# A change to a kernel

A Trainium2 kernel in raw Bass. Each change is traced through the code before it is run; then its result is given, and at the end why.

## The inputs

From the reference program:

~~~python
D_MODEL = 1024
BATCH = 1
SEQ = 512
DEPTH = 1
HG_HEADS = 8
HG_DK = 128
HG_DV = D_MODEL // HG_HEADS
HG_CHUNK = 64
RET_HEADS = 8
RET_DV = D_MODEL // RET_HEADS
RET_DK = RET_DV // 2
RET_CHUNK = 128
ROPE_BASE = 10000.0
EPS = 1e-6
HG_Q = HG_HEADS * HG_DK
HG_V = HG_HEADS * HG_DV
RET_Q = RET_HEADS * RET_DK
RET_V = RET_HEADS * RET_DV
SPLITS = [HG_Q, HG_Q, HG_V, HG_V, RET_Q, RET_Q, RET_V, RET_V, D_MODEL, D_MODEL]
D_IN = sum(SPLITS)
DEPTH_2 = 2
N_A_LAYERS = DEPTH_2 // 2
N_B_LAYERS = DEPTH_2 - N_A_LAYERS
CONV_WIDTH = 31
HEAD_DIM = 64
N_HEADS = D_MODEL // HEAD_DIM
N_KV_HEADS = N_HEADS // 4
GROUP = N_HEADS // N_KV_HEADS
WINDOW = 128
BLOCK = 128
N_BUCKETS = 32
MAX_DISTANCE = 128
D_FF = -(-8 * D_MODEL // (3 * 256)) * 256
NEG_INF = -1e30
_drawn_inputs = setup_inputs
def setup_inputs(seed=0):
    out = dict(first_inputs(seed))
    for name, value in second_inputs(seed + 1).items():
        if name != "x":
            out[name + "_2"] = value
    return out
def setup_inputs(seed=0):
    import zlib
    import numpy as np
    out = dict(_drawn_inputs(seed))
    spreads = {}
    factors = {'norm_g': 3.268,
     'b_ada': 3.12,
     'hg_lb_logits': 7.003,
     'hg_norm_g': 8.0,
     'ret_norm_g': 8.0,
     'conv_b_pw1_2': 3.627,
     'conv_ln_b_2': 3.868,
     'norm_kv_2': 4.274,
     'sinks_2': 8.0}
    for name, (base, spread) in spreads.items():
        noise = np.random.default_rng([zlib.crc32(name.encode()), seed]).standard_normal(out[name].shape)
        drawn = base * np.exp(spread * noise) if base else spread * noise
        out[name] = __import__('jax').numpy.asarray(drawn.astype(out[name].dtype))
    for name, factor in factors.items():
        out[name] = (out[name] * factor).astype(out[name].dtype)
    return out
~~~

## The kernel

This version passes the check below. Parts that the changes do not touch are left out, as marked.

~~~python
from contextlib import ExitStack
import numpy as np
import concourse.bass as bass
from concourse import mybir
F32 = mybir.dt.float32
F32R = mybir.dt.float32r
I32 = mybir.dt.int32
ACT = mybir.ActivationFunctionType
ALU = mybir.AluOpType
AX_X = mybir.AxisListType.X
P = 128
T = 512
D = 1024
KC = D // P
NT = T // P
# ... lines 16 to 23 left out
TAPS = 31
# ... lines 25 to 35 left out
FF_ORDER, FF_STARTS = ff_order()
FF_PAIRS = len(FF_ORDER)
FF_MIXES = sum(FF_PARTS[:MIXED_PARTS]) // 2
HALF = KC // 2
TH = T // 2
PAIRED = tuple(c + h * HALF for c in range(HALF) for h in range(2))
AH = 16
KVH = 4
HD = 64
BAND = 256
# ... lines 46 to 48 left out
DVE_CHUNKS = (0, 2, 3, 4)
POOL_CHUNK = 1
SHARED_CHUNK = 2
SHARED_AT = 29
PART_CHUNK = 4
PART_AT = 16
PE_FIRST = 4
PE_CONV = KC - PE_FIRST
POOL_TAPS_FROM = 6
POOL_TAPS = [(POOL_CHUNK, k) for k in range(TAPS)] + [(SHARED_CHUNK, k) for k in range(SHARED_AT, TAPS)]
TAP_BANKS = (0, 2, 3)
TAP_RUNS = (8, 10, 12, 12, 12, 12, 12)
def tap_schedule():
    stop = {c: {SHARED_CHUNK: SHARED_AT, PART_CHUNK: PART_AT}.get(c, TAPS) for c in DVE_CHUNKS}
    done, bank, last, order, runs, n = {c: 0 for c in DVE_CHUNKS}, {}, {}, [], [], 0
    free = list(TAP_BANKS)
    for upto in range(1, KC + 1):
        left = sum(stop[c] - done[c] for c in DVE_CHUNKS)
        run = []
        for _ in range(TAP_RUNS[upto - 1] if upto < KC else left):
            new = [c for c in DVE_CHUNKS if c < upto and c not in bank and c not in order]
# ... lines 70 to 78 left out
                free.append(bank.pop(c))
                order.append(c)
# ... lines 81 to 86 stand in the diff
SPREAD = (TAP_SETS - 1) * FOLD + T
FIRST_SETS = (PART_AT // FOLD,) + (0,) * (PE_CONV - 1)
# ... lines 89 to 107 left out
VEC = {}
# ... lines 109 to 113 left out
    VEC[_name] = _at
    _at += _n
VECS = _at
# ... lines 117 to 121 left out
class Steps:
    def __init__(self, eng, sem):
        self.eng, self.sem = eng, sem
# ... lines 125 to 130 left out
    def mark(self, ins):
        ins.then_inc(self.sem, 1)
        self.local += 1
        return self.local
    def wait(self, local=None):
        v = self.base + (self.local if local is None else local)
        self.eng.wait_ge(self.sem, v if self.i is None else self.i * self.per + v)
    def done(self, ins):
        self.mark(ins)
        self.wait()
def program(nc, weights, ada_in, xT, x_turned, vec_in, sinks_in, rel_in, ret_tab, lvl_in, eye_in, tri_in, hot_in, ident_in, taps_in,
            rel_scratch, glu_scratch, outT):
    ctx = ExitStack()
    with ctx:
        def sb(name, shape, dt=F32, where=ctx):
            return where.enter_context(nc.sbuf_tensor(name, shape, dt))
        def sem(name):
            return ctx.enter_context(nc.semaphore(name))
# ... lines 149 to 164 left out
        vec = sb("vec", [P, VECS])
        ones_r = sb("ones_r", [P, P], F32R)
        ones = ones_r[:].bitcast(F32)
        ident = sb("ident", [P, P])
        eps_col = sb("eps_col", [P, 1])
# ... lines 170 to 172 left out
        sq = sb("sq", [P, 2, T])
# ... lines 174 to 178 left out
        first = ExitStack()
# ... lines 180 to 218 left out
        first.close()
        second = ExitStack()
        sb("line_up", [P, XB_PAD], where=second)
# ... lines 222 to 227 stand in the diff
        conv_mem = ExitStack()
        packs = sb("packs", [P, PE_CONV, FOLD * TAP_SETS, GROUP], where=conv_mem)
        glu = sb("glu", [P, KC, GLU], where=conv_mem)
        tap_table = sb("tap_table", [P, PE_CONV * FOLD * TAP_SETS + GROUP], where=conv_mem)
        conv = sb("conv", [P, KC, T], where=conv_mem)
        fold = sb("fold", [P, P], where=conv_mem)
        early_mem = ExitStack()
        hot = sb("hot", [33, REACH + 1], where=early_mem)
        rel = sb("rel", [33, AH], where=early_mem)
# ... lines 237 to 242 stand in the diff
        sums = sb("sums", [P, 2, 2, 3, T], F32R, where=mix_mem)
        sum_hi, sum_lo = sums[:, :, 0], sums[:, :, 1]
        diff = sb("diff", [P, T], where=mix_mem)
        hid_top = sb("hid_top", [P, 4 * TH + 3 * 2 * TH], F32R, where=mix_mem)
        mix_mem.close()
        square_mem = ExitStack()
        sb("below_squares", [P, 3 * HALF * 2 * TH + 2 * 3 * T], where=square_mem)
        squares = sb("squares", [P, 6, T], where=square_mem)
        square_mem.close()
        attn_mem = ExitStack()
        bias = sb("bias", [P, AH, BAND], where=attn_mem)
# ... lines 254 to 268 left out
        gps = ctx.enter_context(nc.psum_tensor("gps", [P, SLOTS, T], F32))
        aps = ctx.enter_context(nc.psum_tensor("aps", [P, 4, T], F32))
# ... lines 271 to 281 left out
        product = sem("product")
        tap_added = sem("tap_added")
# ... lines 284 to 301 left out
        sq_ready = sem("sq_ready")
# ... lines 303 to 306 left out
        sum_done = sem("sum_done")
        rstd_ready = sem("rstd_ready")
# ... lines 309 to 334 left out
        glu_out = [sem(f"glu_out{m}") for m in range(PE_CONV)]
# ... lines 336 to 340 left out
        spread_in = [sem(f"spread_in{m}") for m in range(PE_CONV)]
        conv_full = sem("conv_full")
        conv_copied = sem("conv_copied")
# ... lines 344 to 350 stand in the diff
        part_added = sem("part_added")
        silu_done = sem("silu_done")
# ... lines 353 to 388 left out
        def vcol(name, c=0):
            return vec[:, VEC[name] + c:VEC[name] + c + 1]
        def vdyn(name, c):
            return vec[:, bass.ds(c + VEC[name], 1)]
# ... lines 393 to 401 left out
            size, h = P >> level, (P >> level) // 2
            return view(ap, h - 1, [[size, 2 * P // size], [2 * P + 1, 2], [0, h]])
# ... lines 404 to 409 stand in the diff
        rows_of = bass.AP(aps.ap().tensor, aps.ap().offset, [list(aps.ap().ap[0]), [T + P, NT], [1, P]])
        products = [hbuf[:, 0, :], hbuf[:, 1, :], hbuf[:, 2, :], sq[:, 0, :], sq[:, 1, :]]
# ... lines 412 to 414 left out
        EYE_BLOCK = P // 2
        RMS_MIX, RMS_FIRST, RMS_LN, RMS_FF0, RMS_ATTN, RMS_FF1, RMS_LAST = range(7)
# ... lines 417 to 423 stand in the diff
        LAST_ROWS = [(c, HALVES[0]) for c in range(KC - 2)] + [(c, slice(0, T)) for c in range(KC - 2, KC)] + [(c, HALVES[1]) for c in range(KC - 2)]
        LAST_BANKS = (gps[:, 3, 0:TH], gps[:, 0, TH:])
        X_MIX, X_CONV_IN, X_PW2, X_KV, X_Q = range(5)
        UP_SUM, UP_ROW, GATE_ROW = ((aps[:, 2, 0:TH], gps[:, 2, 0:TH]), (aps[:, 3, 0:TH], gps[:, 3, 0:TH]), (gps[:, 0, :], gps[:, 1, :]))
        UP_ROWS = (aps[:, 2:4, 0:TH], gps[:, 2:4, 0:TH])
        NORM_BANK = gps[:, 1, :]
        MIX_BANKS, BLOCK_BANKS = aps[:, 0:2, :], aps[:, 2:4, :]
        MIX_T2, MIX_T3, MIX_T1, MIX_T4 = (MIX_BANKS[:, n // 2, n % 2 * TH:(n % 2 + 1) * TH] for n in range(4))
        SQUARES = [sq[:, 0, :], sq[:, 1, :]] + [squares[:, n, :] for n in range(5)] + [hbuf[:, 0, :]]
        def staged(f):
            return gps[:, 0:2, :] if f % FF_PAIRS == 0 else aps[:, 0:2, :]
# ... lines 435 to 469 left out
        def _(sp):
# ... lines 471 to 485 left out
            sp.dma_start(sink[:], sinks_in.to_broadcast([P, AH])).then_inc(consts_in, 16)
# ... lines 487 to 532 left out
        def _(pool):
# ... lines 534 to 551 left out
            TT(lead_hi, mixed[:, 0, :], ones[:, 0:1].to_broadcast([P, T]), ALU.mult).then_inc(lead_high, 1)
# ... lines 553 to 560 left out
            def tap(i):
                c, k = POOL_TAPS[i]
                pool.wait_ge(product, i + 1)
                if i > 1:
                    pool.wait_ge(tap_added, i - 1)
                if c == SHARED_CHUNK and k == SHARED_AT:
                    pool.wait_ge(conv_done, TAPS_END.index(c) + 1)
                TT(conv[:, c, :], conv[:, c, :], products[(i - 1) % len(products)], ALU.add).then_inc(tap_added, 1)
            def taps(first, last):
                for i in range(max(first, 1), last):
                    tap(i)
            pool.wait_ge(both_ready, 1)
            for n in range(SLOTS, 2 * KC):
                w_low(START["pw1"] + n // SLOTS, n % SLOTS)
                if n >= POOL_TAPS_FROM:
                    taps(2 * (n - POOL_TAPS_FROM), 2 * (n - POOL_TAPS_FROM) + 2)
            at = 2 * (2 * KC - POOL_TAPS_FROM)
            taps(at, at + 3)
            w_low(START["pw2"], 0)
            taps(at + 3, at + 6)
            w_low(START["pw2"], 1)
            taps(at + 6, TAPS)
            total = hbuf[:, 3, :]
# ... lines 584 to 590 stand in the diff
            def lows(first, last):
                with pool.Fori(first, last) as i:
# ... lines 593 to 606 left out
            def add_squares(n, first, last):
                for m in range(first, last):
                    pool.wait_ge(sq_ready, KC * n + m + 1)
# ... lines 610 to 633 left out
        def _(act):
            own = Steps(act, act_own)
            def w_high(I, j):
                act.wait_ge(raw_in[j], I * 16 + 16)
                act.wait_ge(tile_done[j], I + 1)
                nc.scalar.copy(w_hi[:, j, :], w_raw[:, j, :]).then_inc(hi_ready[j], 1)
# ... lines 640 to 645 left out
            def tables():
                nc.scalar.preload_act_table_set(LN)
            def rms_square(n, c, src):
                if c >= 2:
                    act.wait_ge(sum_done, SUMS[n] - KC + c - 1)
                nc.scalar.activation(sq[:, c % 2, :], src, ACT.Square).then_inc(sq_ready, 1)
            def rms_finish(n, out=rstd, bank=aps[:, 0, :]):
                act.wait_ge(sum_done, SUMS[n])
                own.done(nc.scalar.activation(lnv[:], bank, ACT.Ln, bias=eps_col[:], scale=1.0 / D))
                nc.scalar.activation(out[:], lnv[:], ACT.Exp, scale=-0.5).then_inc(rstd_ready, 1)
            def gain_high(dst, c, gain):
                nc.scalar.mul(dst[:, c, :], res[:, c, :], gain(c)).then_inc(xh_ready, 1)
            act.dma_start(vec[:], vec_in).then_inc(vec_loaded, 16)
# ... lines 659 to 661 left out
            nc.scalar.activation(c_sigmoid[:], vec[:, VEC["c"]:VEC["c"] + KC], ACT.Sigmoid).then_inc(c_sig, 1)
            tables()
            for c in range(KC):
# ... lines 665 to 668 left out
                nc.scalar.activation(FIRST_SQUARES[c % len(FIRST_SQUARES)], x0[:, c, :], ACT.Square).then_inc(sq_ready, 1)
# ... lines 670 to 673 left out
            nc.scalar.activation(lbt[:, 2:4, :], lbt[:, 0:2, :], ACT.Exp).then_inc(lb_exp, 1)
            for c in range(KC):
                bank = shift_banks[c % len(shift_banks)]
                act.wait_ge(shift_parts, c + 1)
                nc.scalar.copy(shift_rows[:, c % 2, :], bank[:, 0:P]).then_inc(shift_copied, 1)
# ... lines 679 to 681 left out
                own.wait()
                nc.scalar.activation(xa_hi[:, c, :], hbuf[:, c % 4, :], ACT.Identity, bias=mod[:, c:c + 1]).then_inc(xh_ready, 1)
# ... lines 684 to 688 left out
            with act.Fori(0, PAIRS) as p:
# ... lines 690 to 697 left out
                def decays(e):
# ... lines 699 to 701 left out
                    nc.scalar.activation(hbuf[:, 1, :], cum[:, e, :], ACT.Exp).then_inc(decay_ready, 1)
                def keys_by_token(u, dst):
                    nc.scalar.copy(dst[:].rearrange("p n k -> p (n k)"), bank(u)[:, 0:3 * P]).then_inc(taken[u % 4], 1)
# ... lines 705 to 708 left out
                def head_rstd(e):
# ... lines 710 to 716 left out
                    for r, dst in enumerate((lnv, rstd)):
                        u = U_NORM[e][r]
                        act.wait_ge(taken[u % 4], p * USES[u % 4] + (u // 4 + 2))
                        nc.scalar.activation(dst[:], dst[:], ACT.Exp, scale=-0.5).then_inc(hnorm, 1)
# ... lines 721 to 724 left out
                for e in range(2):
                    nc.scalar.activation(sq[:, e, :], chunk(2 + e), ACT.Sigmoid).then_inc(q_sig, 1)
                tables()
                act.wait_ge(f_ready, p + 1)
                nc.scalar.activation(forget[:], forget[:], ACT.Ln).then_inc(logf_ready, 1)
# ... lines 730 to 746 left out
                for n in range(2):
# ... lines 748 to 751 left out
                    nc.scalar.copy(rqk[:, n, :], b).then_inc(evicted[2 + n], 1)
# ... lines 753 to 765 left out
                def gate_product(c, e, first):
                    b = chunk(c) if c < PAIR_CHUNKS - 1 else full(at(c), c % SLOTS)
                    if first:
# ... lines 769 to 771 left out
                        nc.scalar.activation(sq[:, e, :], b, ACT.Sigmoid).then_inc(gate_sig, 1)
                    else:
                        act.wait_ge(evicted[(c - 2) % SLOTS], at(c - 2) + 2)
                        nc.scalar.activation(sq[:, e, :], b, ACT.Sigmoid).then_inc(evicted[c % SLOTS], 1)
# ... lines 776 to 796 left out
            for c in range(KC):
                if c in (0, KC - 1):
                    act.wait_ge(mixed_ready, 2 * PAIRS + (0 if c == 0 else 1))
                nc.scalar.copy(xa_hi[:, c, :], mixed[:, c, :]).then_inc(m_hi, 1)
# ... lines 801 to 803 left out
            def residual(phase, n, gain=None, dst=None, double=None, first_ahead=0, chunks=KC):
                tables()
                for c in range(chunks):
# ... lines 807 to 816 left out
                    square.then_inc(sq_ready, 1)
            residual("w_out", RMS_FIRST, lambda c: conv_gain[:, c:c + 1], xb_hi, lambda c: vcol("final_g", c), first_ahead=1)
            ahead(START["pw1"], 0)
            act.wait_ge(sum_done, SUMS[RMS_FIRST])
            own.done(nc.scalar.activation(lnv[:], aps[:, 0, :], ACT.Ln, bias=eps_col[:], scale=1.0 / D))
            nc.scalar.activation(rstd[:], lnv[:], ACT.Exp, scale=-0.5)
            nc.scalar.activation(sq[:, 0, :], lnv[:], ACT.Exp, scale=-1.0).then_inc(rstd_ready, 1)
            act.wait_ge(double_ready, 1)
            act.wait_ge(rstd_ready, RMS_FIRST + 1)
            own.done(nc.scalar.activation(lnv[:], sq[:, 1, :], ACT.Ln, bias=eps_col[:], scale=1.0 / D))
            nc.scalar.activation(sq[:, 0, :], lnv[:], ACT.Exp, scale=-0.5).then_inc(second_ready, 1)
            act.wait_ge(rel_copied, 2)
            act.dma_start(rel_scratch, rel_rows[:, None, :].to_broadcast([AH, P, REACH + 1])).then_inc(rel_out, 16)
            def tap_products(first, last):
                for i in range(max(first, 0), max(last, 0)):
                    c, k = POOL_TAPS[i]
                    src, w = glu[:, c, k:k + T], vcol("w_dw", c + k * KC)
# ... lines 834 to 845 stand in the diff
                    ahead(I, j)
                ahead(I, j + 1)
                tap_products(4 * c + 6 - 2 * POOL_TAPS_FROM, 4 * c + 8 - 2 * POOL_TAPS_FROM)
                act.wait_ge(evicted[j + 1], I + 2)
                nc.scalar.activation(conv[:, c, :], conv[:, c, :], ACT.Sigmoid, bias=vcol("b_pw1", c + KC)).then_inc(sig_ready, 1)
                tap_products(4 * c + 8 - 2 * POOL_TAPS_FROM, 4 * c + 10 - 2 * POOL_TAPS_FROM)
            for j in range(SLOTS):
                act.wait_ge(evicted[j], START["pw2"] + 1)
# ... lines 854 to 874 stand in the diff
                nc.scalar.activation(conv[:, c, :], hbuf[:, c % 4, :], ACT.Silu, bias=vcol("ln_b", c)).then_inc(silu_done, 1)
            raw, high = [blocks_of(w_raw, s) for s in range(2)], [blocks_of(w_hi, s, sum_hi) for s in range(2)]
            def first_row_high(I, s):
                act.wait_ge(raw_in[2 * s], I * 16 + 16)
                act.wait_ge(tile_done[2 * s], I + 1)
                nc.scalar.copy(w_hi[:, 2 * s, :], w_raw[:, 2 * s, :]).then_inc(hi_ready[2 * s], 1)
            def last_block_high(I, s):
                act.wait_ge(raw_in[2 * s + 1], I * 16 + 16)
                act.wait_ge(tile_done[2 * s + 1], I + 1)
                nc.scalar.copy(high[s]["w22"], raw[s]["w22"]).then_inc(hi_ready[2 * s + 1], 1)
            def sums_high(I, f, s):
                act.wait_ge(tile_done[2 * s + 1], I + 1)
                act.wait_ge(sum_made, 3 * f + 2)
                nc.scalar.copy(sum_hi[:, s, 0:2, :], staged(f)).then_inc(sum_high, 1)
            def last_sum_high(f, s):
                act.wait_ge(sum_made, 3 * f + 3)
                nc.scalar.copy(high[s]["sum4"], staged(f)[:, 0, :]).then_inc(sum_high, 1)
            def diff_to_high(I, f, s):
                act.wait_ge(diff_made, f + 1)
                act.wait_ge(tile_done[2 * s + 1], I + 1)
                nc.scalar.copy(high[s]["diff"], diff[:]).then_inc(diff_high, 1)
            def copied(f, step, dst, src):
                act.wait_ge(product_done, 4 * f + step)
                nc.scalar.copy(dst, src).then_inc(partial_copied, 1)
            def residual_mix(layer, phase, n, x_mix, first_ahead=0):
                gain = lambda c: vcol("norm_ffn", layer * KC + PAIRED[c])
                up, f0 = START[f"up{layer}"], layer * FF_PAIRS
                def scale(c):
# ... lines 903 to 918 left out
                def mixes_high(m):
                    act.wait_ge(mix_made, HALF * layer + m + 1)
                    nc.scalar.copy(x_mix[:, :, m, 0, :], MIX_BANKS.rearrange("p a (b t) -> p (a b) t", t=TH)).then_inc(mix_high, 1)
                def square(c):
                    nc.scalar.activation(SQUARES[c], res[:, PAIRED[c], :], ACT.Square).then_inc(sq_ready, 1)
# ... lines 924 to 967 left out
                for n in range(2):
                    nc.scalar.copy(x_mix[:, 2 * n:2 * n + 2, HALF - 1, 0, :], halves(MIX_BANKS[:, n, :])).then_inc(mix_high, 1)
                square(7)
            residual_mix(0, "pw2", RMS_FF0, xb_mix, first_ahead=1)
            def ffn(layer, hidden, norm, n_next, gain=None, dst=None):
                f0, up, down = layer * FF_PAIRS, START[f"up{layer}"], START[f"down{layer}"]
                def silu(I, s):
                    act.wait_ge(evicted[s], I + 2)
                    nc.scalar.activation(sq[:, s, :], sq[:, s, :], ACT.Silu).then_inc(silu_ready, 1)
                def row_copy(s, part, k):
# ... lines 978 to 980 left out
                    nc.scalar.copy(halves(hbuf[:, 0, :]), UP_ROWS[s]).then_inc(row_copied, 1)
                def hidden_high(s, part, k):
# ... lines 983 to 985 left out
                    elif part >= MIXED_PARTS:
                        nc.scalar.copy(halves(hidden[:, k, :]), UP_ROWS[s]).then_inc(hid_high, 1)
                    elif k % 2 == 1:
                        nc.scalar.copy(hid_double(k // 2)[:, :, 0, :], UP_ROWS[s]).then_inc(hid_high, 1)
# ... lines 990 to 1051 left out
                if layer == 0:
# ... lines 1053 to 1055 left out
                    act.dma_start(bias[:], band).then_inc(bias_in, 16)
# ... lines 1057 to 1063 left out
            act.wait_ge(sum_done, SUMS[RMS_ATTN])
# ... lines 1065 to 1082 left out
            def attention_high(c):
                act.wait_ge(o_full, c + 1)
                nc.scalar.copy(xb_hi[:, c, :], gps[:, c % SLOTS, :]).then_inc(o_hi, 1)
            def attention_exp(c):
                for e in range(2):
                    hh = 2 * c + e
                    for n in range(NT):
                        s = scores[:, e, n, P if n == 0 else 0:BAND]
                        act.wait_ge(min_ready, NT * hh + n + 1)
                        nc.scalar.activation(s, s, ACT.Exp, bias=row_min[:, e, n:n + 1], scale=-1.0,
                                             accum_out=row_sum[:, e, n:n + 1])
# ... lines 1094 to 1108 left out
            for h, cols in enumerate(HALVES):
                act.wait_ge(half_added, h + 1)
                nc.scalar.activation(sq[:, 1, cols], res[:, KC - 1, cols], ACT.Square).then_inc(sq_ready, 1)
                act.wait_ge(sum_done, SUMS[RMS_LAST] + h)
                own.done(nc.scalar.activation(lnv[:, cols], aps[:, h, cols], ACT.Ln, bias=eps_col[:], scale=1.0 / D))
                nc.scalar.activation(rstd[:, cols], lnv[:, cols], ACT.Exp, scale=-0.5).then_inc(rstd_ready, 1)
        @block.vector
        def _(dve):
            own = Steps(dve, dve_own)
            TT, TS, STT = nc.vector.tensor_tensor, nc.vector.tensor_scalar, nc.vector.scalar_tensor_tensor
            silu_c = mixed[:, KC - 2:, :].rearrange("p k t -> p (k t)")
            def full(I, j):
                dve.wait_ge(tile_done[j], I + 2)
                return gps[:, j, :]
            for j in range(SLOTS):
                dve.sem_inc(evicted[j], 1)
                dve.sem_inc(taken[j], 1)
            dve.sem_inc(gates_used, 1)
# ... lines 1127 to 1138 stand in the diff
                        h(c + 3)
            def gain_low(b, c, gain, hi, lo):
                dve.wait_ge(xh_ready, KC * b + c + 1)
                STT(lo[:, c, :], res[:, c, :], gain(c), hi[:, c, :].bitcast(F32), ALU.mult, ALU.subtract).then_inc(x_ready, 1)
            own.done(nc.vector.memset(lnv[:, 0:P], 1.0))
            TT(ones_r[:], lnv[:, 0:P], lnv[:, 0:P], ALU.mult)
            nc.vector.memset(eps_col[:], EPS).then_inc(made, 1)
# ... lines 1146 to 1149 left out
            l0, l1 = (vec[:, VEC[n]:VEC[n] + KC] for n in ("lb0", "lb1"))
# ... lines 1151 to 1159 left out
            for m in range(1, KC - 1):
                dve.wait_ge(sq_ready, m + 1)
# ... lines 1162 to 1173 left out
            def scaled_input(c):
                if c == 0:
                    dve.wait_ge(mix_added, KC - 2)
                    dve.wait_ge(rstd_ready, RMS_MIX + 1)
                if c >= 4:
                    dve.wait_ge(x_ready, c - 3)
                own.wait(gain_at[c])
                STT(hbuf[:, c % 4, :], x0[:, c, :], mix_gain[:, c:c + 1], rstd[:], ALU.mult, ALU.mult).then_inc(h_ready, 1)
# ... lines 1182 to 1199 left out
            with dve.Fori(0, PAIRS) as p:
# ... lines 1201 to 1277 left out
                def normalize(e, r, dst):
                    u = U_AV[e][r]
                    dve.wait_ge(hnorm, p * 4 + (2 * e + r + 1))
                    TT(dst, aps[:, u % 4, :], (lnv, rstd)[r][:], ALU.mult).then_inc(taken[u % 4], 1)
# ... lines 1282 to 1286 left out
                def branch_gate(c, e, r):
                    was_evicted(c)
                    was_evicted(c - 2)
                    TT(gates[:, 2 * r + e, :], gates[:, 2 * r + e, :], sq[:, e, :], ALU.mult).then_inc(gates_used, 1)
# ... lines 1291 to 1294 left out
                own.wait()
                own.done(TS(key[:], forget[:], -1.0, 1.0, ALU.mult, ALU.add))
                TS(forget[:], forget[:], TINY, None, ALU.max).then_inc(f_ready, 1)
                for e in range(2):
                    dve.wait_ge(q_sig, p * 2 + (e + 1))
                    TT(q[:, e, :], gps[:, 2 + e, :], sq[:, e, :], ALU.mult).then_inc(evicted[2 + e], 1)
# ... lines 1301 to 1307 left out
                own.wait()
                def branch_column(e):
                    c = GATE_CHUNKS[e]
                    dve.wait_ge(raw_in[c % SLOTS], at(c) * 16 + 16)
                    own.done(nc.vector.tensor_tensor_reduce(
                        hbuf[:, 2:4, :].rearrange("p e t -> p (e t)"), w_raw[:, c % SLOTS, :], silu_c, op0=ALU.mult, op1=ALU.add,
                        scale=1.0, scalar=0.0, accum_out=gate_sum[:, e:e + 1]))
# ... lines 1315 to 1378 left out
                TT(xa_lo[:, c, :], mixed[:, c, :], xa_hi[:, c, :].bitcast(F32), ALU.subtract).then_inc(m_lo, 1)
            nc.vector.memset(rel[32:33, :], NEG).then_inc(rel_copied, 1)
# ... lines 1381 to 1386 stand in the diff
            for m in range(PE_CONV):
                TT(packs[:, m], tap_table[:, m * n:(m + 1) * n, None].to_broadcast([P, n, GROUP]), mask, ALU.mult)\
# ... lines 1389 to 1395 left out
            def residual(phase, n, scale=None, shift=None, build=None, double=False):
                def add_squares(m):
                    dve.wait_ge(sq_ready, KC * n + m + 1)
# ... lines 1399 to 1410 left out
                for c in range(KC):
# ... lines 1412 to 1418 left out
                    if scale is not None:
                        ins = STT(res[:, c, :], b, scale(c), res[:, c, :], ALU.mult, ALU.add)
                    elif shift is not None:
                        ins = STT(res[:, c, :], b, shift(c), res[:, c, :], ALU.add, ALU.add)
# ... lines 1423 to 1429 left out
                    gain_low(build[0], KC - 1, *build[1:])
            residual("w_out", RMS_FIRST, scale=lambda c: mod[:, 2 * KC + c:2 * KC + c + 1],
# ... lines 1432 to 1437 stand in the diff
            TT(lnv[:], rstd[:], sq[:, 0, :], ALU.mult).then_inc(both_ready, 1)
            dve.wait_ge(sq_ready, KC * RMS_FIRST + KC)
            def normed_residual(c):
                STT(res[:, c, :], res[:, c, :], vcol("final_g", c), rstd[:], ALU.mult, ALU.mult).then_inc(res_ready, 1)
            made_at = {}
            def taps(plan):
                for c, k, b, last in plan:
                    src, w, bank = glu[:, c, k:k + T], vcol("w_dw", c + k * KC), aps[:, b, :]
                    if k == 0:
                        dve.wait_ge(evicted[2 * (c % 2)], START["pw1"] + c // 2 + 2)
# ... lines 1448 to 1454 stand in the diff
                            made_at[c] = own.mark(STT(bank, src, w, bank, ALU.mult, ALU.add))
                        else:
                            STT(conv[:, c, :], src, w, bank, ALU.mult, ALU.add).then_inc(conv_done, 1)
            bank_of = {c: b for run in TAP_PLAN for c, _, b, _ in run}
            def halves_in(c):
                I, j = START["pw1"] + c // 2, 2 * (c % 2)
                TT(conv[:, c, :], full(I, j + 1), lnv[:], ALU.mult).then_inc(evicted[j + 1], 1)
                own.mark(TT(gps[:, j, :], full(I, j), lnv[:], ALU.mult))
                return I, j
            def gate(c, I, j, scaled_at):
                dve.wait_ge(sig_ready, c + 1)
# ... lines 1466 to 1471 stand in the diff
                I, j = halves_in(c)
                scaled_at = own.local
# ... lines 1474 to 1492 stand in the diff
            last_high = [blocks_of(w_hi, s, sum_hi)["sum4"] for s in range(2)]
            first_sum, second_sum = (lambda f: staged(f)[:, 0, :]), (lambda f: staged(f)[:, 1, :])
# ... lines 1495 to 1511 left out
            def residual_mix(layer, phase, n, x_mix, shift=None):
# ... lines 1513 to 1546 left out
                def mix(m):
                    c = 2 * m + 1
                    evicted_before(c)
                    own.wait(made[m])
                    at = own.mark(STT(MIX_T2, second(c), gain(c), MIX_T1, ALU.mult, ALU.subtract))
                    STT(MIX_T3, second(c), gain(c), block_bank(c - 1)[:, TH:], ALU.mult, ALU.subtract)
                    own.wait(at)
                    STT(MIX_T4, first(c), gain(c), MIX_T2, ALU.mult, ALU.subtract).then_inc(mix_made, 1)
# ... lines 1555 to 1699 left out
            def attention_min(c):
                for e in range(2):
                    hh = 2 * c + e
                    dve.wait_ge(s_full, hh + 1)
                    for n in range(NT):
                        k = slice(P if n == 0 else 0, BAND)
                        o = (n % 2) * BAND
                        nc.vector.tensor_tensor_reduce(
                            scores[:, e, n, k], aps[:, 2 * e + n // 2, o + k.start:o + k.stop], bias[:, hh, k],
                            op0=ALU.add, op1=ALU.min, scale=1.0, scalar=sink_neg[:, hh:hh + 1],
                            accum_out=row_min[:, e, n:n + 1]).then_inc(min_ready, 1)
# ... lines 1711 to 1744 left out
        def _(pe):
# ... lines 1746 to 2033 left out
            dense(START["w_out"], 2, xa, part=(1, KC))
            layer("w_out", xa, first=3)
# ... lines 2036 to 2041 stand in the diff
                    mm(gps[:, SLOTS - 1, 0:n], xb_hi[:, 0, 0:P], xb_hi[:, 0, 0:n], start=True, stop=True)
            def column_sums(out, src, first, last):
                for g in range(NT):
                    ins = mm(out[g * GROUP:(g + 1) * GROUP, 0:P], ones[:, 0:GROUP], src[:, g * P:(g + 1) * P], start=first, stop=last)
                return ins
            def to_rows(src):
                for g in range(NT):
                    rows = slice(g * GROUP, (g + 1) * GROUP)
                    ins = mm(aps[:, g, g * P:(g + 1) * P], fold[rows, :], src[rows, :], start=True, stop=True)
                return ins
            def add_to_mean(src, first=False, last=False):
                return column_sums(aps[:, 1, :], src, first, last)
            def packed_taps(m):
# ... lines 2055 to 2057 left out
                for q in range(FIRST_SETS[m], TAP_SETS):
                    for g in range(FOLD):
                        last = mm(gps[g * GROUP:(g + 1) * GROUP, m, :], packs[:, m, g * TAP_SETS + q, :],
                                  spreads[m][:, g, q * FOLD:q * FOLD + T], start=q == FIRST_SETS[m], stop=q == TAP_SETS - 1)
                last.then_inc(conv_full, 1)
            for m in range(PE_CONV):
                packed_taps(m)
                if m == 2:
                    pe.wait_ge(conv_sum, 1)
# ... lines 2067 to 2094 stand in the diff
            dense_abreast(START["pw2"], xa, lambda k: pe.wait_ge(xh_ready, KC * X_PW2 + k + 1), x_wait(X_PW2))
            layer("pw2", xa, first=SLOTS)
            highs, lows = [blocks_of(w_hi, s, sum_hi) for s in range(2)], [blocks_of(w_lo, s, sum_lo) for s in range(2)]
# ... lines 2098 to 2108 left out
            def seven_products(f, I, s, x, lead=None, mixes=None):
# ... lines 2110 to 2116 left out
                def product(name, out, start=False, k0=0, k1=HALF):
# ... lines 2118 to 2135 left out
                product("w11", UP_ROW[s], start=True).then_inc(product_done, 1)
# ... lines 2137 to 2145 left out
                if in_turn:
                    product("diff", UP_SUM[s], start=True, k0=split).then_inc(product_done, 1)
# ... lines 2148 to 2150 left out
                product("w12", GATE_ROW[s][:, 0:TH]).then_inc(tile_done[2 * s], 1)
                pe.wait_ge(partial_copied, 4 * f + 3)
                product("sum1", UP_ROW[s]).then_inc(product_done, 1)
# ... lines 2154 to 2157 left out
                product("sum4", GATE_ROW[s][:, TH:]).then_inc(tile_done[2 * s + 1], 1)
            def ffn(layer_n, norm, x_mix, hidden):
# ... lines 2160 to 2170 left out
                for part in range(MIXED_PARTS):
                    lead_down, last_down = (FF_ORDER.index(("down", part, m)) for m in (0, KC // 2 - 1))
                    quads(at, lead_down // 2)
                    for n in range(lead_down // 2 * 2, last_down // 2 * 2 + 2):
                        if n == lead_down:
                            pe.wait_ge(hid_low, mixed_at(layer_n, part + 1, 0))
                        kind, _, _ = FF_ORDER[n]
# ... lines 2178 to 2182 left out
                ready_k = lambda k: pe.wait_ge(rows_free, f0 + FF_ORDER.index(("up", MIXED_PARTS, k)) + 3)
# ... lines 2184 to 2343 left out
def tap_sets(w_dw):
    taps = np.zeros((FOLD * TAP_SETS, D), np.float32)
    taps[:TAPS] = w_dw
    taps = taps[:, PE_FIRST * P:].reshape(TAP_SETS, FOLD, PE_CONV, FOLD, GROUP)
# ... lines 2348 to 2390 left out
def kernel(**inputs):
# ... lines 2392 to 2415 left out
    aps = {k: nc.dram_tensor(f"{k}_dram", v.shape, mybir.dt.from_np(v.dtype), kind="ExternalInput").ap()
# ... lines 2417 to 2423 left out
~~~

## The check

Each version is built for the chip and then run in the instruction-level simulator with its race detector on. The run must end, and the outputs must be finite and agree with the reference within bounds. A version can fail by a data race, a semaphore race, a deadlock, NaN or inf, wrong values, a read of memory that it has not written, or a refusal by the build. The simulator fills memory that was never written with NaN and refuses most reads of bytes that still belong to an earlier tile.

## Change 1, to the kernel above

~~~diff
--- before.py
+++ after.py
@@ -81,6 +81,8 @@
         runs.append(run)
     return runs, order
 TAP_PLAN, TAPS_END = tap_schedule()
+LN_SQUARES = (PE_FIRST + 1, DVE_CHUNKS[0], POOL_CHUNK, PART_CHUNK, PE_FIRST + 2, SHARED_CHUNK, TAPS_END[-1], KC - 1)
+LN_POOLED = 5
 FOLD = 4
 TAP_SETS = -(-TAPS // FOLD)
 GROUP = P // FOLD
@@ -222,6 +224,10 @@
         xb_mem = ExitStack()
         xb_mix = sb("xb_mix", [P, 4, HALF, 2, TH], F32R, where=xb_mem)
         xb_mem.close()
+        ln_mem = ExitStack()
+        sb("below_ln_squares", [P, KC * T], where=ln_mem)
+        ln_squares = sb("ln_squares", [P, KC, T], where=ln_mem)
+        ln_mem.close()
         xb_hi = sb("xb_hi", [P, KC, T], F32R, where=second)
         xb_lo = sb("xb_lo", [P, KC, T], F32R, where=second)
         res = sb("res", [P, KC, T], where=second)
@@ -237,6 +243,8 @@
         rel_rows = sb("rel_rows", [AH, REACH + 1], where=early_mem)
         early_mem.close()
         spread_part = sb("spread_part", [P, FOLD, SPREAD], where=conv_mem)
+        dw_bias = sb("dw_bias", [P, KC], where=conv_mem)
+        dw_mean = sb("dw_mean", [P, 2], where=conv_mem)
         conv_mem.close()
         mix_mem = ExitStack()
         x_blocks = sb("x_blocks", [P, 3, HALF, 2, TH], F32R, where=mix_mem)
@@ -344,7 +352,12 @@
         conv_done = sem("conv_done")
         conv_sum = sem("conv_sum")
         mean_done = sem("mean_done")
-        center_done = sem("center_done")
+        bias_parts = sem("bias_parts")
+        bias_ready = sem("bias_ready")
+        squares_added = sem("squares_added")
+        mean_square = sem("mean_square")
+        mean_copied = sem("mean_copied")
+        var_ready = sem("var_ready")
         mean_small = sem("mean_small")
         mean_rows = sem("mean_rows")
         rstd_small = sem("rstd_small")
@@ -404,6 +417,7 @@
         def close(ap, level):
             return ap.rearrange("p (n e h) -> p n e h", e=2, h=(P >> level) // 2)
         spreads = [spread_part] + [spread[:, m] for m in range(PE_CONV - 1)]
+        mean_wide, square_total = sq[:, 0, :], sq[:, 1, :]
         def by_tile(t):
             return t.rearrange("p (g t) -> p g t", t=P)
         small = by_tile(lnv)
@@ -417,7 +431,7 @@
         SUMS = {}
         USED = {}
         for n in range(7):
-            SUMS[n] = SUMS.get(n - 1, 0) + (KC if n == RMS_LN else 1)
+            SUMS[n] = SUMS.get(n - 1, 0) + 1
             USED[n] = USED.get(n - 1, 0) + (KC - 2 if n - 1 in (RMS_FIRST, RMS_FF0, RMS_ATTN, RMS_FF1) else 0)
         FIRST_SQUARES = [sq[:, 0, :], sq[:, 1, :]] + [hbuf[:, n, :] for n in range(4)]
         HALVES = (slice(0, TH), slice(TH, T))
@@ -584,7 +598,16 @@
             pool.wait_ge(tap_added, TAPS - 1)
             pool.wait_ge(conv_done, TAPS_END.index(DVE_CHUNKS[0]) + 1)
             TT(total, conv[:, DVE_CHUNKS[0], :], conv[:, POOL_CHUNK, :], ALU.add).then_inc(conv_sum, 1)
+            def add_ln_squares(first, last):
+                for n in range(first, last):
+                    pool.wait_ge(sq_ready, KC * RMS_LN + n + 1)
+                    if n > 1:
+                        pool.wait_ge(squares_added, n - 1)
+                    TT(square_total, ln_squares[:, LN_SQUARES[0], :] if n == 1 else square_total, ln_squares[:, LN_SQUARES[n], :], ALU.add)\
+                        .then_inc(squares_added, 1)
             taps(TAPS, len(POOL_TAPS))
+            pool.wait_ge(tap_added, len(POOL_TAPS) - 1)
+            add_ln_squares(1, LN_POOLED)
             w_low(START["pw2"], 2)
             w_low(START["pw2"], 3)
             pool.sem_inc(diff_low, 1)
@@ -834,12 +857,13 @@
                     if k == 0 or k == SHARED_AT and c == SHARED_CHUNK:
                         act.wait_ge(evicted[2 * (c % 2)], START["pw1"] + c // 2 + 2)
                     if k == 0:
-                        nc.scalar.activation(conv[:, c, :], src, ACT.Identity, bias=vcol("b_dw", c), scale=w).then_inc(product, 1)
+                        nc.scalar.activation(conv[:, c, :], src, ACT.Identity, bias=dw_bias[:, c:c + 1], scale=w).then_inc(product, 1)
                     else:
                         if i > len(products):
                             act.wait_ge(tap_added, i - len(products))
                         nc.scalar.mul(products[(i - 1) % len(products)], src, w).then_inc(product, 1)
             nc.scalar.preload_act_table(ACT.Sigmoid)
+            act.wait_ge(bias_ready, 1)
             for c in range(KC):
                 I, j = START["pw1"] + c // 2, 2 * (c % 2)
                 if c > 0:
@@ -854,21 +878,40 @@
             ahead(START["pw2"], 0)
             def conv_out(m):
                 act.wait_ge(conv_full, m + 1)
-                nc.scalar.activation(conv[:, PE_FIRST + m, :], gps[:, m, :], ACT.Identity, bias=vcol("b_dw", PE_FIRST + m))\
+                nc.scalar.activation(conv[:, PE_FIRST + m, :], gps[:, m, :], ACT.Identity, bias=dw_bias[:, PE_FIRST + m:PE_FIRST + m + 1])\
                   .then_inc(conv_copied, 1)
             at = 4 * KC + 6 - 2 * POOL_TAPS_FROM
             tap_products(at, len(POOL_TAPS))
-            for m in range(1, PE_CONV):
-                conv_out(m)
+            def ln_square(c):
+                nc.scalar.activation(ln_squares[:, c, :], conv[:, c, :], ACT.Square).then_inc(sq_ready, 1)
+            tables()
+            conv_out(1)
+            act.wait_ge(conv_copied, 1)
+            ln_square(PE_FIRST + 1)
+            act.wait_ge(conv_done, TAPS_END.index(DVE_CHUNKS[0]) + 1)
+            ln_square(DVE_CHUNKS[0])
+            act.wait_ge(tap_added, TAPS - 1)
+            ln_square(POOL_CHUNK)
+            act.wait_ge(part_added, 1)
+            ln_square(PART_CHUNK)
+            conv_out(2)
+            act.wait_ge(conv_copied, 2)
+            ln_square(PE_FIRST + 2)
+            act.wait_ge(tap_added, len(POOL_TAPS) - 1)
+            ln_square(SHARED_CHUNK)
+            act.wait_ge(conv_done, len(TAPS_END))
+            ln_square(TAPS_END[-1])
+            conv_out(3)
+            act.wait_ge(conv_copied, 3)
+            ln_square(KC - 1)
             act.wait_ge(mean_done, 1)
             nc.scalar.mul(small[:, 0, :], aps[:, 1, 0:P], -1.0 / D).then_inc(mean_small, 1)
-            tables()
-            for c in range(KC):
-                act.wait_ge(center_done, c + 1)
-                rms_square(RMS_LN, c, conv[:, c, :])
-            act.wait_ge(sum_done, SUMS[RMS_LN])
-            own.done(nc.scalar.activation(small[:, 1, :], gps[:, 0, 0:P], ACT.Ln, bias=eps_col[:], scale=1.0 / D))
-            nc.scalar.activation(small[:, 2, :], small[:, 1, :], ACT.Exp, scale=-0.5).then_inc(rstd_small, 1)
+            nc.scalar.activation(small[:, 3, :], aps[:, 1, 0:P], ACT.Square, scale=1.0 / D).then_inc(mean_square, 1)
+            act.wait_ge(mean_rows, 1)
+            nc.scalar.copy(by_tile(mean_wide), rows_of).then_inc(mean_copied, 1)
+            act.wait_ge(var_ready, 2)
+            own.done(nc.scalar.activation(small[:, 2, :], small[:, 1, :], ACT.Ln, bias=eps_col[:]))
+            nc.scalar.activation(small[:, 2, :], small[:, 2, :], ACT.Exp, scale=-0.5).then_inc(rstd_small, 1)
             for c in range(KC):
                 act.wait_ge(h_ready, KC + c + 1)
                 nc.scalar.activation(xa_hi[:, c, :], hbuf[:, c % 4, :], ACT.Silu, bias=vcol("ln_b", c)).then_inc(xh_ready, 1)
@@ -1127,12 +1170,22 @@
             dve.sem_inc(mixed_ready, 1)
             dve.sem_inc(rows_free, 2)
             def x_build(src, gain, hi, lo):
-                dve.wait_ge(rstd_ready, RMS_LN + 1)
+                centred = {}
+                def center(c):
+                    centred[c] = own.mark(TT(src[:, c, :], src[:, c, :], mean_wide, ALU.add))
                 def h(c):
+                    own.wait(centred[c])
                     STT(by_tile(hbuf[:, c % 4, :]), by_tile(src[:, c, :]), gain(c), rows_of, ALU.mult, ALU.mult).then_inc(h_ready, 1)
                 for c in range(3):
-                    h(c)
+                    center(c)
+                dve.wait_ge(rstd_ready, RMS_LN + 1)
+                h(0)
+                h(1)
+                center(3)
+                h(2)
                 for c in range(KC):
+                    if c + 4 < KC:
+                        center(c + 4)
                     dve.wait_ge(silu_done, c + 1)
                     TT(lo[:, c, :], src[:, c, :], hi[:, c, :].bitcast(F32), ALU.subtract).then_inc(x_ready, 1)
                     if c + 3 < KC:
@@ -1381,6 +1434,7 @@
             nc.vector.memset(glu[:, :, 0:PAD], 0.0)
             nc.vector.memset(glu[:, :, PAD + T:], 0.0)
             nc.vector.memset(fold[:], 1.0 / GROUP)
+            nc.vector.memset(dw_bias[:], 1.0 / D)
             dve.wait_ge(taps_loaded, 16)
             n = FOLD * TAP_SETS
             mask = tap_table[:, None, PE_CONV * n:].to_broadcast([P, n, GROUP])
@@ -1432,6 +1486,11 @@
                      build=(X_CONV_IN, lambda c: conv_gain[:, c:c + 1], xb_hi, xb_lo), double=True)
             dve.wait_ge(rel_full, 1)
             TS(rel_rows[:], aps[0:AH, 3, 0:REACH + 1], -1.0, None, ALU.mult).then_inc(rel_copied, 1)
+            dve.wait_ge(bias_parts, 1)
+            own.done(nc.vector.tensor_tensor_reduce(
+                dw_bias[:], aps[:, 2, 0:KC], dw_bias[:], op0=ALU.mult, op1=ALU.add, scale=1.0, scalar=0.0,
+                accum_out=dw_mean[:, 0:1]))
+            TT(dw_bias[:], vec[:, VEC["b_dw"]:VEC["b_dw"] + KC], dw_mean[:, 0:1].to_broadcast([P, KC]), ALU.subtract).then_inc(bias_ready, 1)
             dve.wait_ge(rstd_ready, RMS_FIRST + 1)
             TT(sq[:, 1, :], aps[:, 1, :], sq[:, 0, :], ALU.mult).then_inc(double_ready, 1)
             dve.wait_ge(second_ready, 1)
@@ -1448,7 +1507,7 @@
                         before = [n for n, d in enumerate(TAPS_END) if bank_of[d] == b and n < TAPS_END.index(c)]
                         if before:
                             dve.wait_ge(conv_done, before[-1] + 1)
-                        made_at[c] = own.mark(TS(bank, src, w, vcol("b_dw", c), ALU.mult, ALU.add))
+                        made_at[c] = own.mark(TS(bank, src, w, dw_bias[:, c:c + 1], ALU.mult, ALU.add))
                     else:
                         own.wait(made_at[c])
                         if not last:
@@ -1466,6 +1525,7 @@
                 own.wait(scaled_at)
                 STT(glu[:, c, PAD:PAD + T], gps[:, j, :], vcol("b_pw1", c), conv[:, c, :], ALU.add, ALU.mult).then_inc(evicted[j], 1)
             dve.wait_ge(both_ready, 1)
+            dve.wait_ge(bias_ready, 1)
             for c in range(KC):
                 if c > 0:
                     taps(TAP_PLAN[c - 1][:-2])
@@ -1474,19 +1534,21 @@
                 if c > 0:
                     taps(TAP_PLAN[c - 1][-2:])
                 gate(c, I, j, scaled_at)
-            taps(TAP_PLAN[KC - 1])
+            part_end = [n for n, (c, _, _, last) in enumerate(TAP_PLAN[KC - 1]) if c == PART_CHUNK and last][0] + 2
+            taps(TAP_PLAN[KC - 1][:part_end])
             dve.wait_ge(conv_done, TAPS_END.index(PART_CHUNK) + 1)
             dve.wait_ge(conv_full, 1)
             TT(conv[:, PART_CHUNK, :], gps[:, 0, :], conv[:, PART_CHUNK, :], ALU.add).then_inc(part_added, 1)
-            dve.wait_ge(mean_rows, 1)
-            for c in range(KC):
-                TT(by_tile(conv[:, c, :]), rows_of, by_tile(conv[:, c, :]), ALU.add).then_inc(center_done, 1)
-            for c in range(KC // 2):
-                normed_residual(c)
-            dve.wait_ge(center_done, KC)
+            taps(TAP_PLAN[KC - 1][part_end:])
+            dve.wait_ge(mean_square, 1)
+            dve.wait_ge(sum_done, SUMS[RMS_LN])
+            STT(small[:, 1, :], gps[:, 1, 0:P], 1.0 / D, small[:, 3, :], ALU.mult, ALU.subtract).then_inc(var_ready, 1)
+            dve.wait_ge(var_ready, 1)
+            TS(small[:, 1, :], small[:, 1, :], 0.0, None, ALU.max).then_inc(var_ready, 1)
+            dve.wait_ge(mean_copied, 1)
             dve.wait_ge(x_ready, KC * X_PW2)
             x_build(conv, lambda c: vcol("ln_g", c), xa_hi, xa_lo)
-            for c in range(KC // 2, KC):
+            for c in range(KC):
                 normed_residual(c)
             raw = [blocks_of(w_raw, s) for s in range(2)]
             last_low = [blocks_of(w_lo, s, sum_lo)["sum4"] for s in range(2)]
@@ -2036,6 +2098,7 @@
             pe.wait_ge(hot_in_sem, 32)
             pe.wait_ge(rel_copied, 1)
             mm(aps[0:AH, 3, 0:REACH + 1], rel[:], hot[:], start=True, stop=True).then_inc(rel_full, 1)
+            mm(aps[:, 2, 0:KC], ones[:], vec[:, VEC["b_dw"]:VEC["b_dw"] + KC], start=True, stop=True).then_inc(bias_parts, 1)
             layer_then("pw1", KC // 2, xb, x_wait(X_CONV_IN), lambda: sum_running(RMS_FIRST, double=True))
             def keep_busy(passes, n=T):
                 for _ in range(passes):
@@ -2067,28 +2130,30 @@
                     add_to_mean(hbuf[:, 3, :], first=True)
                     pe.wait_ge(conv_copied, 1)
                     add_to_mean(conv[:, PE_FIRST + 1, :])
+            def add_to_squares(src, first=False, last=False):
+                return column_sums(gps[:, 1, :], src, first, last)
             pe.wait_ge(conv_copied, 2)
             add_to_mean(conv[:, PE_FIRST + 2, :])
-            pe.wait_ge(conv_copied, PE_CONV - 1)
-            add_to_mean(conv[:, KC - 1, :])
             pe.wait_ge(tap_added, len(POOL_TAPS) - 1)
             add_to_mean(conv[:, SHARED_CHUNK, :])
-            for c in TAPS_END:
-                if c not in (DVE_CHUNKS[0], SHARED_CHUNK, PART_CHUNK):
-                    pe.wait_ge(conv_done, TAPS_END.index(c) + 1)
-                    add_to_mean(conv[:, c, :])
             pe.wait_ge(part_added, 1)
-            add_to_mean(conv[:, PART_CHUNK, :], last=True).then_inc(mean_done, 1)
-            keep_busy(2)
+            add_to_mean(conv[:, PART_CHUNK, :])
+            pe.wait_ge(squares_added, LN_POOLED - 1)
+            add_to_squares(square_total, first=True)
+            pe.wait_ge(sq_ready, KC * RMS_LN + LN_POOLED + 1)
+            add_to_squares(ln_squares[:, SHARED_CHUNK, :])
+            pe.wait_ge(conv_done, len(TAPS_END))
+            add_to_mean(conv[:, TAPS_END[-1], :])
+            pe.wait_ge(sq_ready, KC * RMS_LN + LN_POOLED + 2)
+            add_to_squares(ln_squares[:, TAPS_END[-1], :])
+            pe.wait_ge(conv_copied, PE_CONV - 1)
+            add_to_mean(conv[:, KC - 1, :], last=True).then_inc(mean_done, 1)
+            pe.wait_ge(sq_ready, KC * RMS_LN + KC)
+            add_to_squares(ln_squares[:, KC - 1, :], last=True).then_inc(sum_done, 1)
             pe.wait_ge(mean_small, 1)
             to_rows(small[:, 0, :]).then_inc(mean_rows, 1)
-            keep_busy(4)
-            for c in range(KC):
-                if c > 0:
-                    keep_busy(1, P)
-                pe.wait_ge(sq_ready, KC * RMS_LN + c + 1)
-                column_sums(gps[:, 0, :], sq[:, c % 2, :], c == 0, c == KC - 1).then_inc(sum_done, 1)
-            keep_busy(4)
+            keep_busy(6)
+            pe.wait_ge(mean_copied, 1)
             pe.wait_ge(rstd_small, 1)
             to_rows(small[:, 2, :]).then_inc(rstd_ready, 1)
             keep_busy(6)
~~~

### Trace

1. Hunks in order.
- `LN_SQUARES`, `LN_POOLED = 5`: the order of eight squares.
- `ln_mem`: `ln_squares`, an alias behind a `KC * T` filler.
- `dw_bias`, `dw_mean` in `conv_mem`.
- Six new semaphores; `center_done` goes.
- `mean_wide`, `square_total` = `sq[:, 0]`, `sq[:, 1]`.
- `SUMS[RMS_LN]` grows by 1 instead of KC.
- GpSimd: `add_ln_squares`.
- ScalarE: `dw_bias` operands, reordered `conv_out`, eight `ln_square`, mean, mean square, mean copy, variance logarithm.
- VectorE: centring inside `x_build`, the bias mean, a split last tap run, variance.
- TensorE: a bias matmul in `aps` bank 2, square sums in `gps` bank 1, new waits.

2. Which bytes does `ln_squares` share? The filler is 8·512 = 4096 floats, equal to `xb_hi`, so `ln_squares` lies on `xb_lo`. Its first write is `ln_square(PE_FIRST + 1)`, after `conv_copied` 1, itself after `act.wait_ge(conv_full, m + 1)` with m = 1. That increment follows every pw1 matmul in the TensorE queue, and the Trainium skill's TensorE page says matmuls complete in program order. `xb_lo` is dead by then. `xb_mix` covers the region later, behind pw2, which follows the last square sum.

3. Is `dw_bias` clear of its neighbours? `early_mem` holds at most 512 + 16 + 512 floats, because `REACH + 1` must fit one bank. `spread_part` is 4·540 = 2160 floats from the same base, so `dw_bias` lies above the early buffers. `conv_mem` is about 14,990 floats against 15,360 in `mix_mem`, so the peak need not grow. The extent of `first` is left out.

4. Bias arithmetic. `mm(aps[:, 2, 0:KC], ones[:], vec...)` puts eight column sums on every partition. `tensor_tensor_reduce` multiplies them by the 1/1024 memset and sums, giving the mean of b_dw. `own.done` waits before the `TT` reads `dw_mean` and overwrites `dw_bias`. Is the memset complete before the reduce? Between them stands `residual("w_out")`, whose `add_squares` waits on `sq_ready` from ScalarE squares of `res`, which VectorE wrote after the memset. Operands are one PSUM and one SBUF tensor, which is legal. Bank 2 is next written by taps, behind VectorE's own `bias_ready` wait. ScalarE waits on `bias_ready` before its first product. TensorE issues the matmul before pw1, so no cycle forms.

5. Do the eight squares cover all chunks? The order is 5, 0, 1, 4, 6, 2, `TAPS_END[-1]`, 7, so the seventh must be 3. Part of `tap_schedule` is left out. Taking the taps in turn: runs 8, 10, 12, 12 leave 0 at 28, 2 at 10, 3 at 4. Nine more finish 0 with 2 at 13 and 3 at 7. Then 4 needs 16 rounds, 2 needs 16, 3 needs 24. Chunk 3 ends last, and chunk 4 ends near tap 99, past the 78 before the final run, so `part_end` finds it. On that reading the coverage is complete.

6. Counts. `sq_ready` starts at 16. GpSimd trip n = 1 waits for 18 and adds squares of 5 and 0; n = 2 waits for 19 and `squares_added` 1; n = 4 waits for 21 and adds chunk 6. That gives four increments, and TensorE waits for `LN_POOLED - 1` = 4. It then waits for 22, 23 and 24 for chunks 2, 3 and 7. One `sum_done` matches the new `SUMS`. `POOL_TAPS` has 33 entries, so 30 and 32 are the right `tap_added` values for chunks 1 and 2.

7. Could the reordered ScalarE stream hang? It waits for `part_added`, which needs the taps of 4 and `conv_full` 1. TensorE stops at `conv_sum` after m = 2; GpSimd gives that after `tap_added` 30 and chunk 0, both from products issued earlier. `conv_out(2)` needs `conv_full` 3, already issued. Everything advances.

8. `sq[:, 0]` and `sq[:, 1]` were product buffers. `pool.wait_ge(tap_added, len(POOL_TAPS) - 1)` precedes `square_total`, and `mean_wide` comes after `mean_rows`, later still. No product is lost.

9. Square sums write `gps` bank 1, whose reader `conv_out(1)` is covered by `conv_copied` 1. The mean accumulates in `aps` bank 1. The two groups share no bank, and each opens with one `first=True` per quadrant.

10. Now the mean's readers. ScalarE issues `nc.scalar.mul(small[:, 0, :], aps[:, 1, 0:P], -1.0 / D).then_inc(mean_small, 1)`, then `nc.scalar.activation(small[:, 3, :], aps[:, 1, 0:P], ACT.Square, scale=1.0 / D).then_inc(mean_square, 1)`. TensorE issues `pe.wait_ge(mean_small, 1)` and then `to_rows(small[:, 0, :])`. With g = 1 that writes `aps[:, 1, 128:256]` on all 128 partitions. Does anything hold that write behind the Square? `mean_small` reaches 1 when the first ScalarE instruction ends; the Square comes after it. TensorE's `sq_ready` wait for 24 is met before ScalarE even waits on `mean_done`. The only waiter on `mean_square` is VectorE, and TensorE waits on nothing from VectorE here. The pair is unordered.

11. Do they touch the same memory? The columns differ, 0–127 against 128–255, but both lie in `aps` bank 1, in all four quadrants. The Trainium skill's PSUM page says a TensorE write and a ScalarE read in one bank and quadrant collide even on disjoint columns, and that guarding must be by bank. Before the change the `mul` was the only printed read of this mean, and `mean_small` covered it; the added Square is a second reader left outside that wait.

12. The rest of the chain. `var_ready` 1 then 2 orders the subtraction, clamp and logarithm. The second `to_rows` waits for `mean_copied`, which covers the `rows_of` copy. VectorE centres `conv` only after `mean_copied`, behind all sums and squares. In `x_build`, `h(4)` follows `center(4)` and `silu_done` 2, so `hbuf[:, 0]` is free. `normed_residual` now runs eight times after `x_build`, with `rstd` unchanged.

13. Weighing: values, counts and liveness hold on the printed lines. The one fault is the unordered pair in `aps` bank 1: ScalarE's Square read against the g = 1 matmul write. The forecast is a data race of the bank-conflict kind; doubt remains because the byte ranges are disjoint.

Verdict before the run: it fails with a data race (chance of passing: 30 in 100).

### Result

The version failed with a data race.

~~~text
PsumBankConflict: PSUM bank conflict (core 0): PE WRITE(aps) and the earlier Activation READ(aps) both use PSUM bank 5, partitions 0-31, and nothing orders them: the earlier instruction is Activation instruction #446 and engine PE is only synchronized with Activation instructions through #445.
Prior Instruction I-2247 : ACT Activation out=[dt.float32@lnv_set+384:[[512, 128], [1, 128]]] in=[dt.float32@aps_set+512:[[2048, 128], [1, 128]], 0, 0.0009765625, 0] func=ActivationFunctionType.Square  update:S[mean_square]++1
Current Instruction I-9739 :  PE Matmult out=[dt.float32@aps_set+640:[[2048, 128], [1, 128]]] in=[dt.float32@lnv_set+16384:[[512, 32], [1, 128]], dt.float32@fold_set+4096:[[128, 32], [1, 128]]] start_tensor_calc=True stop_tensor_calc=True tile_size=(32, 128) tile_position=(32, 0) 
~~~

## Trying a fix

Steps 10 and 11 found this fault. Activation #446, I-2247, is the mean Square reading `aps` and raising `mean_square`; `mean_small` synchronizes TensorE only through #445. Write I-9739 is the g = 1 matmul of `to_rows`. It must wait for `mean_square`, which no printed TensorE line does.

~~~diff
--- before.py
+++ after.py
@@ -2152,4 +2152,5 @@
             add_to_squares(ln_squares[:, KC - 1, :], last=True).then_inc(sum_done, 1)
             pe.wait_ge(mean_small, 1)
+            pe.wait_ge(mean_square, 1)
             to_rows(small[:, 0, :]).then_inc(mean_rows, 1)
             keep_busy(6)
~~~

The semaphore rises when the Square ends, so both ScalarE reads of bank 1 precede every matmul of the first `to_rows`. The Square needs nothing after `mean_done`, so no cycle forms, and a second waiter changes no count. VectorE's variance read of `gps` bank 1 is covered through `rstd_small`. A fault that the early stop hid, likely in lines left out, is the remaining risk. Chance of passing: 87 in 100.

The patched version passed the check.

The pass confirms that TensorE's added wait closes the reported conflict and shows no second fault in the simulator; the patched version was not run on a chip. The patch cures the fault, since the whole first `to_rows` now follows the Square. It gives up only the overlap of those two, and the change otherwise stands. The run does not test each hunk alone.

## Why change 1 failed

The deciding rule, stated by the Trainium skill's PSUM page, is that order between engines is needed per bank and quadrant, not per address. Before the change the `mul` was the only printed read of the mean sums, so `mean_small` was enough.

A chip could be harmed: the PSUM page measures overlapping accesses of this kind as `PSUM_COLLISION` with wrong read data. Whether these two overlap in a given execution was not tested.

The trace in hindsight. Steps 10 and 11 decided it, and both hold. The result settles step 13's doubt: disjoint bytes are no protection.

Step 5's counts agree with the printed code as far as it goes: the first seven runs total 78, and the chunk stops 31, 29, 31 and 16 total 107, so tap 99 falls in the last run. Its claim that chunk 3 ends last rests on left-out lines of `tap_schedule`. Step 3's space sum rests partly on the left-out value of `GLU`; its `REACH` bound follows from the printed `aps[0:AH, 3, 0:REACH + 1]`.

One detail of step 7 is wrong: the `conv_done` of chunk 0 comes from VectorE's own taps, not from a ScalarE product. Its conclusion stands. The failing run ended at the race, so it tests nothing that runs after it; the patched version, which keeps those lines, passed the simulator.

To carry over. When a second read of a PSUM bank is added after the instruction whose semaphore releases that bank to TensorE, check that TensorE's wait covers the new read too, by bank and quadrant even where the columns are disjoint.
